# A change to a kernel

A Trainium2 kernel in raw Bass. Each change is traced through the code before it is run; then its result is given, and at the end why.

## The inputs

From the reference program:

~~~python
D_MODEL = 1024
BATCH = 1
SEQ = 512
DEPTH = 2
N_META = 16
GRID_W = 64
EPS = 1e-6
MLA_HEADS = D_MODEL // 128
MLA_NOPE = 64
MLA_ROPE = 32
MLA_V = 64
MLA_Q_RANK = D_MODEL // 4
MLA_KV_RANK = D_MODEL // 8
ROPE_THETA = 10000.0
Q_BLOCK = 128
NAT_HEADS = D_MODEL // 128
NAT_DIM = 64
WIN_ROWS = 8
WIN_COLS = 16
HY_WIDTH = D_MODEL // 2
HY_ORDER = 2
HY_SHORT = 3
HY_BANDS = 16
HY_EMB = 1 + 2 * HY_BANDS
HY_FFN = 64
HY_DIRS = 2
HY_TARGET = 1e-2
HY_MIN_RATE = math.log(1.0 / HY_TARGET) / 1.5
HY_MAX_RATE = math.log(1.0 / HY_TARGET) / 0.3
CF_WIDTH = D_MODEL // 2
CF_KERNEL = 31
MOE_GROUPS = 4
MOE_EXPERTS = 8
MOE_TOPK = 2
MOE_HIDDEN = D_MODEL // 4
A_IN_SIZES = (MLA_Q_RANK, MLA_KV_RANK, MLA_ROPE, NAT_HEADS * NAT_DIM, NAT_HEADS * NAT_DIM, NAT_HEADS * NAT_DIM)
A_OUT_WIDTH = MLA_HEADS * MLA_V + NAT_HEADS * NAT_DIM
C_IN_WIDTH = (HY_ORDER + 1) * HY_WIDTH + 2 * CF_WIDTH
C_OUT_WIDTH = HY_WIDTH + CF_WIDTH
~~~

The reference program's inputs, by name, type and shape:

~~~text
x: float32 [1, 512, 1024]
meta_tokens: float32 [16, 1024]
norm_mix: float32 [2, 1024]
norm_ffn: float32 [2, 1024]
norm_final: float32 [1024]
a_w_in: float32 [1, 1024, 1952]
mla_q_norm: float32 [1, 256]
mla_w_uq: float32 [1, 256, 768]
mla_kv_norm: float32 [1, 128]
mla_w_ukv: float32 [1, 128, 1024]
nat_rpb: float32 [1, 8, 15, 31]
a_w_out: float32 [1, 1024, 1024]
c_w_in: float32 [1, 1024, 2560]
hy_short_w: float32 [1, 3, 1536]
hy_short_b: float32 [1, 1536]
hy_ffn_w1: float32 [1, 33, 64]
hy_ffn_b1: float32 [1, 64]
hy_ffn_w2: float32 [1, 64, 64]
hy_ffn_b2: float32 [1, 64]
hy_ffn_w3: float32 [1, 64, 2048]
hy_sin_freq: float32 [1, 64]
hy_log_decay: float32 [1, 2, 2, 512]
hy_bias: float32 [1, 2, 512]
cf_dw_w: float32 [1, 31, 512]
cf_dw_b: float32 [1, 512]
cf_ln_g: float32 [1, 512]
cf_ln_b: float32 [1, 512]
c_w_out: float32 [1, 1024, 1024]
moe_w_group: float32 [2, 1024, 4]
moe_b_group: float32 [2, 4]
moe_w_router: float32 [2, 4, 1024, 8]
moe_b_router: float32 [2, 4, 8]
moe_w1: float32 [2, 4, 8, 1024, 256]
moe_w3: float32 [2, 4, 8, 1024, 256]
moe_w2: float32 [2, 4, 8, 256, 1024]
~~~

## The kernel

This version passes the check below. Parts that the changes do not touch are left out, as marked.

~~~python
import math
from contextlib import ExitStack
import numpy as np
import concourse.bass as bass
from concourse import mybir
F32 = mybir.dt.float32
I32 = mybir.dt.int32
ALU = mybir.AluOpType
ACT = mybir.ActivationFunctionType
AX = mybir.AxisListType
P = 128
D = 1024
KC = D // P
META = 16
SEQ = 512
T = META + SEQ
HT = T // 2
NT = 5
EPS = 1e-6
HEADS = 8
NOPE, ROPE, VD = 64, 32, 64
QK = NOPE + ROPE
QR, KVR = 256, 128
# ... lines 24 to 30 stand in the diff
HYC = HYW // P
CFK = 31
PAD31 = CFK // 2
HY_EMB, HY_FFN = 33, 64
NFFT = 2 * T
NF = T + 1
FC = 5
# ... lines 38 to 43 left out
def time_cols(t):
    return slice(META + P * t, META + P * t + P) if t < 4 else slice(0, META)
def tile_cols(t):
    return slice(P * t, P * t + rows_of(t))
class Chain:
    def __init__(self, sem):
        self.sem, self.n = sem, 0
    def link(self, eng, ins):
        self.n += 1
        ins.then_inc(self.sem, 1)
        eng.wait_ge(self.sem, self.n)
def build(nc, A):
    top = ExitStack()
    def sem(name):
        return top.enter_context(nc.semaphore(name))
    reused = {}
    def sem_again(name):
        if name not in reused:
            reused[name] = sem(name)
        return reused[name]
    def clear(*sems):
        for s in sems:
            nc.gpsimd.sem_clear(s)
    def scope_alloc(scope):
        def alloc(name, shape, dt=F32):
            return scope.enter_context(nc.sbuf_tensor(name, shape, dt))
        return alloc
    with top:
        sb = scope_alloc(top)
        ps = top.enter_context(nc.psum_tensor("ps", [P, 8, 512], F32))
        flat = ps[:, :, :].rearrange("p a b -> p (a b)")
        def pair(s, rows=slice(0, P)):
            return ps[rows, 2 * s:2 * s + 2, 0:HT]
        def halves(ap):
            return ap.rearrange("p (a b) -> p a b", a=2)
        h = sb("h", [P, NT, D])
        ident = sb("ident", [P, P])
        ones = sb("ones", [P, P])
# ... lines 82 to 110 stand in the diff
            s_tp, s_ea, s_ed = sem_again("norm_turned"), sem_again("norm_act_copied"), sem_again("norm_dve_copied")
            with ExitStack() as scope:
                al = scope_alloc(scope)
                gbc = al(f"{tag}_gbc", [P, D])
                ssq, ms, rt, rs = (al(f"{tag}_{n}", [P, NT]) for n in ("ssq", "ms", "rt", "rs"))
                with nc.Block() as block:
                    @block.sync
                    def _(sp):
                        sp.dma_start(gbc[:, :], gain).then_inc(s_gain, 16)
# ... lines 120 to 155 left out
                    def _(pe):
                        if yT is None:
                            return
                        for t in range(NT):
                            r = rows_of(t)
                            pe.wait_ge(s_xn, t + 1)
                            xc = xn[0:r, t, :].rearrange("p (q c) -> p c q", c=KC)
                            for half in range(2):
                                if t == 4:
                                    pe.wait_ge(s_ed if half else s_ea, 1)
                                bank = (2 * t + half) % 8
                                for c in range(4):
                                    last = pe.transpose(ps[:, bank, c * P:c * P + r], xc[:, 4 * half + c, :], ident[0:r, 0:r])
                                last.then_inc(s_tp, 1)
            clear(s_gain, s_set, s_sq, s_ms, s_rt, s_xn, s_tp, s_ea, s_ed)
# ... lines 171 to 183 stand in the diff
                        for k in range(KC):
                            last = pe.matmul(ps[0:rows_of(t), j % 8, :], chunk(k)[:, cols(t)], wo[:, k, n * 512:(n + 1) * 512],
                                             start=k == 0, stop=k == KC - 1)
# ... lines 187 to 220 stand in the diff
            lat, late, val = al(tag + "later", [P, P]), al(tag + "later_e", [NE, NE]), al(tag + "valid", [P, NT])
            f4, f8, erow, ecol, xrow = al(tag + "f4", [P, 4]), al(tag + "f8", [P, 8]), al(tag + "erow", [P, NE]), \
                al(tag + "ecol", [NE, 1]), al(tag + "xrow", [NE, NX])
# ... lines 224 to 233 left out
            s_ld, s_lg, s_ga, s_ex, s_M, s_cum, s_nt, s_base, s_ind, s_xe = sems(
# ... lines 235 to 239 left out
            with nc.Block() as block:
# ... lines 241 to 244 left out
                def _(sp):
                    for dst, name in loads:
                        sp.dma_start(dst, A[name]).then_inc(s_ld, 16)
# ... lines 248 to 270 left out
                def _(act):
                    act.wait_ge(s_ga, 1)
                    act.activation(g4[:, :, :], m4[:, :, :], ACT.Exp).then_inc(s_ex, 1)
                    act.wait_ge(s_ga, 2)
                    act.activation(col(EE), col(TMP), ACT.Exp).then_inc(s_ex, 1)
                @block.vector
                def _(dve):
# ... lines 278 to 336 left out
                    dve.tensor_scalar(ntb[:, :], ones[0:NE, :], nt[:, 0:1], None, ALU.mult).then_inc(s_nt, 1)
# ... lines 338 to 348 left out
                    for k, (rk, ex, b) in enumerate(((RK0, EX0, B0), (RK1, EX1, B1))):
                        tt(pr[:, :, :], OH[:, k, :, :], ps[:, 7, 0:NE].unsqueeze(1).to_broadcast([P, NT, NE]), ALU.mult)
                        reduce(col(b), pr[:, :, :], ALU.add)
                        ts(col(b), col(b), float(CAP), float((NE - 1) * CAP), ALU.mult, ALU.add)
                        ts(col(ex), col(ex), float(CAP), None, ALU.mult)
                        ts(col(LT), col(rk), float(CAP), None, ALU.is_lt)
                        tt(col(TMP), col(ex), col(b), ALU.subtract)
                        tt(col(TMP), col(TMP), col(LT), ALU.mult)
                        tt(col(TMP), col(TMP), col(b), ALU.add)
                        tt(col(TM2), col(TMP), col(rk), ALU.add)
                        do(dve.tensor_copy(posi[:, k, :], col(TM2)))
# ... lines 360 to 587 stand in the diff
                            dve.scalar_tensor_tensor(out=h[0:r, t, :], in0=yg[0:r, n, :], scalar=gate[0:r, k, t:t + 1],
# ... lines 589 to 598 stand in the diff
            Vn = al("Vn", [P, NT, HEADS * VD])
            with ExitStack() as scope:
                al = scope_alloc(scope)
                yT = al("yT_a", [P, KC, T])
                with ExitStack() as s2:
                    xn = scope_alloc(s2)("xn_a", [P, NT, D])
                    norm_phase("nrm0", A["norm_mix0"], xn, yT)
# ... lines 606 to 610 left out
                s_w = [sem(f"a1_w{j}_loaded") for j in range(R)]
                s_wnv, s_job, s_ea, s_ed = sem("a1_wnv_loaded"), sem("a1_product"), sem("a1_act_copied"), sem("a1_dve_copied")
                with ExitStack() as s2:
# ... lines 614 to 616 left out
                    with nc.Block() as block:
                        @block.sync
                        def _(sp):
                            for j in range(NJ):
                                if j >= R:
                                    sp.wait_ge(s_job, j - R + 1)
                                sp.dma_start(wr[:, j % R, :, :], A["wa"][j]).then_inc(s_w[j % R], 16)
                                if j == R - 1:
                                    sp.dma_start(wnv[:, :, :], A["wnv"]).then_inc(s_wnv, 16)
# ... lines 626 to 652 left out
                        def _(act):
                            for j in range(0, NJ + NT, 2):
                                copy_out(j, act, act.copy, s_ea)
                        @block.vector
                        def _(dve):
                            for j in range(1, NJ + NT, 2):
                                copy_out(j, dve, dve.tensor_copy, s_ed)
                with ExitStack() as s2:
# ... lines 661 to 677 left out
                    with nc.Block() as block:
                        @block.sync
                        def _(sp):
                            for dst, name in ((wuq[:, :, :], "wuq"), (wsw[:, :, :], "wsw"), (wkn[:, :], "wkn"), (wv[:, :], "wv"),
                                              (gl[:, :], "gl"), (rc[:, :], "rope_cos"), (rsn[:, :], "rope_sin")):
                                sp.dma_start(dst, A[name]).then_inc(s_ld, 16)
# ... lines 684 to 707 left out
                        def _(pool):
                            pool.wait_ge(s_kr, 1)
                            for g in range(HEADS):
                                pool.tensor_copy(kT[NOPE:QK, g, :], kr[NOPE:QK, :]).then_inc(s_kc, 1)
                            pool.wait_ge(s_kc, HEADS)
# ... lines 713 to 752 left out
                        def _(act):
                            act.wait_ge(s_ms, 2)
                            act.activation(sq[:, 0:2, :], mr[:, :, :], ACT.Sqrt).then_inc(s_rt, 1)
                            for g in range(HEADS):
                                act.wait_ge(s_q, g + 1)
                                act.copy(halves(qT[0:NOPE, g, :]), pair(2 * (g % 2), slice(0, NOPE))).then_inc(s_qa, 1)
                            for g in range(HEADS + NT):
                                act.wait_ge(s_k, g + 1)
                                if g < HEADS:
                                    act.copy(halves(kT[0:NOPE, g, :]), pair(g % 4, slice(0, NOPE))).then_inc(s_ka, 1)
# ... lines 763 to 770 stand in the diff
                al = scope_alloc(scope)
                Pb = al("Pb", [P, 2, NT, T])
                PT = al("PT", [P, 2, NT, T])
                tb = al("tb", [P, HEADS, 14, GRID_W])
                mk = al("mk", [P, GRID_W])
                mx, ng, sm, rc = (al(f"at_{n}", [P, 10]) for n in ("mx", "ng", "sm", "rc"))
                s_tb, s_bias, s_sc, s_ng, s_ex, s_rc, s_pn, s_tr, s_te, s_pv, s_me = (sem(f"at_{n}") for n in (
                    "table_loaded", "bias_ready", "scores", "max_ready", "exps", "reciprocal", "normed",
                    "turned", "turned_copied", "pv", "merged"))
                s_cl = sem("at_meta_cleared")
# ... lines 781 to 787 left out
                with nc.Block() as block:
                    @block.sync
                    def _(sp):
                        sp.dma_start(tb[:, :, :, :], A["nat_table"]).then_inc(s_tb, 16)
# ... lines 792 to 797 stand in the diff
                            if n < STEPS:
                                g, t = divmod(n, NT)
                                s, r = n % 2, rows_of(t)
                                if n >= 2:
                                    pe.wait_ge(s_ex, n - 1)
                                if g < HEADS:
                                    for k in range(2):
                                        last = pe.matmul(ps[0:r, 2 * s + k, 0:HT], qT[0:QK, g, time_cols(t)],
# ... lines 806 to 814 left out
                                last.then_inc(s_sc, 1)
# ... lines 816 to 841 left out
                    def _(dve):
# ... lines 843 to 847 left out
                        for n in range(STEPS + LAG):
                            if n < STEPS:
# ... lines 850 to 860 left out
                                else:
# ... lines 862 to 870 left out
                                    cols = T if t < 4 else META
# ... lines 872 to 890 left out
                    def _(act):
                        for n in range(STEPS + PVLAG + NT):
                            if n < STEPS:
# ... lines 894 to 898 left out
                                if g < HEADS:
                                    if t == 0 and g >= 2:
                                        act.wait_ge(s_tr, NT * (g - 1))
                                    act.activation(halves(prob(n)), pair(n % 2, slice(0, r)), ACT.Exp, bias=ng[0:r, b:b + 1],
                                                   scale=MLA_SCALE, accum_out=sm[0:r, b:b + 1]).then_inc(s_ex, 1)
                                else:
                                    row = prob(n)[:, 0:T if t < 4 else META]
                                    act.activation(row, row, ACT.Exp, bias=ng[0:r, b:b + 1],
                                                   accum_out=sm[0:r, b:b + 1]).then_inc(s_ex, 1)
                            m = n - LAG - NT
                            if m >= 0 and m % NT == 0 and m // NT < NH:
# ... lines 910 to 912 left out
                                act.copy(halves(mT[o:o + 64, g // 2, :]), pair(3, slice(o, o + 64))).then_inc(s_me, 1)
                    @block.gpsimd
                    def _(pool):
                        for n in range(STEPS):
                            g, t = divmod(n, NT)
                            b = n % 10
# ... lines 919 to 926 stand in the diff
            glu = al("glu", [P, HYC, T + 2 * PAD31])
            cc = al("cc", [P, HYC, T])
            with ExitStack() as scope:
                al = scope_alloc(scope)
                yT = al("yT_c", [P, KC, T])
                with ExitStack() as s2:
                    xn = scope_alloc(s2)("xn_c", [P, NT, D])
# ... lines 934 to 938 left out
                sg = al("c1_sigmoid", [P, 2, T])
                sw = al("short_w", [P, NHY, 3])
                sbias = al("short_b", [P, NHY])
                s_w = [sem(f"c1_w{j}_loaded") for j in range(R)]
                s_ld, s_pad, s_job, s_ea, s_ed, s_cv = (sem(f"c1_{n}") for n in (
                    "short_loaded", "pads_set", "product", "act_copied", "gated", "short_done"))
                with nc.Block() as block:
                    @block.sync
                    def _(sp):
                        sp.dma_start(sw[:, :, :], A["short_w"]).then_inc(s_ld, 16)
                        sp.dma_start(sbias[:, :], A["short_b"]).then_inc(s_ld, 16)
                        for j in range(NJ):
                            if j >= R:
                                sp.wait_ge(s_job, j - R + 1)
                            sp.dma_start(wr[:, j % R, :, :], A["wc"][j]).then_inc(s_w[j % R], 16)
# ... lines 954 to 1009 left out
            with ExitStack() as scope:
# ... lines 1011 to 1013 left out
                CD = al("CD", [P, 2 * FC, HYW])
# ... lines 1015 to 1020 left out
                w3 = al("w3f", [HY_FFN, 4, HYW])
                feat = al("feat", [HY_EMB, T])
                w1 = al("w1f", [HY_EMB, HY_FFN])
                w2 = al("w2f", [HY_FFN, HY_FFN])
# ... lines 1025 to 1034 left out
                s_tp, s_zt, s_sp, s_se, s_ab, s_cx, s_iv, s_z, s_dw = (sem(f"c2_{n}") for n in (
# ... lines 1036 to 1038 left out
                with nc.Block() as block:
# ... lines 1040 to 1044 left out
                    def _(sp):
                        for dst, name in small:
                            sp.dma_start(dst, A[name]).then_inc(s_ld, 16)
                        sp.dma_start(dft[:, :, :], A["dft"]).then_inc(s_ld2, 16)
                        sp.dma_start(idft[:, :, :], A["idft"]).then_inc(s_ld2, 16)
# ... lines 1050 to 1136 left out
                    def _(dve):
# ... lines 1138 to 1163 left out
                        for o in range(2):
# ... lines 1165 to 1181 left out
                            for m in range(FC):
                                bank = 2 * (m % 2)
# ... lines 1184 to 1189 left out
                                C, Dm = CD[:, m, :], CD[:, FC + m, :]
# ... lines 1191 to 1206 left out
            with ExitStack() as scope:
                al = scope_alloc(scope)
                wo = al("wo_c", [P, KC, D])
                s_wo = sem("c5_w_loaded")
                with ExitStack() as s2:
# ... lines 1212 to 1216 left out
                    with nc.Block() as block:
                        @block.sync
                        def _(sp):
                            sp.dma_start(lg[:, :, :], A["ln_gb"]).then_inc(s_ld, 16)
                            load_out_weights(sp, wo, A["c_w_out"], s_wo)
                        @block.tensor
                        def _(pe):
                            for n in range(2):
                                for c in range(HYC):
                                    last = pe.matmul(ps[:, n, 0:HT], ones[:, :], cc[:, c, n * HT:(n + 1) * HT], start=c == 0, stop=c == HYC - 1)
                            last.then_inc(s_s1, 1)
                            pe.wait_ge(s_sq, 1)
                            for n in range(2):
                                for c in range(HYC):
                                    last = pe.matmul(ps[:, 2 + n, 0:HT], ones[:, :], sq[:, c, n * HT:(n + 1) * HT], start=c == 0, stop=c == HYC - 1)
                            last.then_inc(s_s2, 1)
                        @block.vector
                        def _(dve):
# ... lines 1235 to 1238 left out
                            dve.tensor_tensor(sq[:, :, :], cc[:, :, :], cc[:, :, :], ALU.mult).then_inc(s_sq, 1)
# ... lines 1240 to 1243 left out
                            dve.tensor_tensor(cc[:, :, :], cc[:, :, :], bc, ALU.mult).then_inc(s_xc, 1)
                        @block.scalar
                        def _(act):
                            act.wait_ge(s_ms, 1)
                            act.activation(rt[:, :], mu[:, :], ACT.Sqrt).then_inc(s_rt, 1)
                            act.wait_ge(s_ld, 16)
                            act.wait_ge(s_xc, 1)
                            for c in range(HYC):
# ... lines 1252 to 1259 stand in the diff
            s_out = sem("output_stored")
            with nc.Block() as block:
                @block.sync
                def _(sp):
                    for t in range(4):
                        sp.dma_start(A["out"][0, P * t:P * t + P, :], xn[:, t, :]).then_inc(s_out, 16)
                    sp.wait_ge(s_out, 64)
# ... lines 1267 to 1272 stand in the diff
    c, s = np.cos(ang), np.sin(ang)
    t["rope_cos"] = np.tile(np.concatenate([c, c]), (4, 1))
    t["rope_sin"] = np.tile(np.concatenate([-s, s]), (4, 1))
# ... lines 1276 to 1310 left out
def lay_out(x):
    a = dict(tables())
    by_chunk = lambda w: w.reshape(P, KC, -1, P).transpose(2, 0, 1, 3)
    cols = lambda v: v.reshape(-1, P).T
# ... lines 1315 to 1334 left out
    half, qc = np.divmod(np.arange(P), GRID_W)
# ... lines 1336 to 1371 left out
~~~

## The check

Each version is built for the chip and then run in the instruction-level simulator with its race detector on. The run must end, and the outputs must be finite and agree with the reference within bounds. A version can fail by a data race, a semaphore race, a deadlock, NaN or inf, wrong values, a read of memory that it has not written, or a refusal by the build. The simulator fills memory that was never written with NaN and refuses most reads of bytes that still belong to an earlier tile.

## Change 1, to the kernel above

~~~diff
--- before.py
+++ after.py
@@ -24,7 +24,8 @@
 WIN_ROWS, WIN_COLS, GRID_W = 8, 16, 64
 GROUPS, EXPERTS, HID = 4, 8, 256
 NE = GROUPS * EXPERTS
-CAP = 96
+CAP = 64
+RING = 4
 NX = (2 * T - 1) // CAP
 SLOTS = (NE + NX) * CAP
 HYW = 512
@@ -82,29 +83,23 @@
         dve_chain, act_chain = Chain(sem("dve_chain")), Chain(sem("act_chain"))
         xs = nc.dram_tensor("xs_rows", [SLOTS, D], F32).ap()
         ys = nc.dram_tensor("ys_rows", [SLOTS, D], F32).ap()
-        s_in, s_one, s_zero, s_clear = sem("inputs_loaded"), sem("ones_set"), sem("zeros_set"), sem("slots_cleared")
-        with ExitStack() as scope:
-            zeros = scope_alloc(scope)("zeros", [CAP, D])
-            with nc.Block() as block:
-                @block.sync
-                def _(sp):
-                    sp.dma_start(h[:, 0:4, :], A["x"].rearrange("b (t p) d -> p (b t) d", p=P)).then_inc(s_in, 16)
-                    sp.dma_start(h[0:META, 4, :], A["meta_tokens"]).then_inc(s_in, 16)
-                    sp.dma_start(ident[:, :], A["ident"]).then_inc(s_in, 16)
-                    sp.wait_ge(s_in, 48)
-                @block.vector
-                def _(dve):
-                    dve.memset(zeros[:, :], 0.0).then_inc(s_zero, 1)
-                    dve.memset(ones[:, :], 1.0).then_inc(s_one, 1)
-                    dve.wait_ge(s_one, 1)
-                @block.scalar
-                def _(act):
-                    act.wait_ge(s_zero, 1)
-                    for n in range(SLOTS // CAP):
-                        act.dma_start(xs[n * CAP:(n + 1) * CAP, :], zeros[:, :]).then_inc(s_clear, 16)
-                    for n in range(NE, NE + NX):
-                        act.dma_start(ys[n * CAP:(n + 1) * CAP, :], zeros[:, :]).then_inc(s_clear, 16)
-                    act.wait_ge(s_clear, 16 * (NE + 2 * NX))
+        s_in, s_one, s_clear = sem("inputs_loaded"), sem("ones_set"), sem("slots_cleared")
+        with nc.Block() as block:
+            @block.sync
+            def _(sp):
+                sp.dma_start(h[:, 0:4, :], A["x"].rearrange("b (t p) d -> p (b t) d", p=P)).then_inc(s_in, 16)
+                sp.dma_start(h[0:META, 4, :], A["meta_tokens"]).then_inc(s_in, 16)
+                sp.dma_start(ident[:, :], A["ident"]).then_inc(s_in, 16)
+                sp.wait_ge(s_in, 48)
+            @block.vector
+            def _(dve):
+                dve.memset(ones[:, :], 1.0).then_inc(s_one, 1)
+                dve.wait_ge(s_one, 1)
+        def clear_slots(eng):
+            rows = [xs[n:n + P, :] for n in range(0, SLOTS, P)] + [ys[n:n + P, :] for n in range(NE * CAP, SLOTS, P)]
+            for r in rows:
+                eng.dma_start(r, A["zeros"]).then_inc(s_clear, 16)
+            eng.wait_ge(s_clear, 16 * len(rows))
         def norm_phase(tag, gain, xn, yT):
             s_gain, s_set, s_sq, s_ms, s_rt, s_xn = (sem_again(f"norm_{n}") for n in (
                 "gain_loaded", "ssq_set", "squares_summed", "mean_ready", "root_ready", "xn_ready"))
@@ -171,13 +166,16 @@
         def load_out_weights(sp, wo, w, s_wo):
             for k in range(KC):
                 sp.dma_start(wo[:, k, :], w[k * P:(k + 1) * P, :]).then_inc(s_wo, 16)
-        def out_phase(tag, chunk, wo, s_wo, cols):
+        def out_phase(tag, chunk, wo, s_wo, cols, tiles, prefetch):
             s_job, s_add = sem(f"{tag}_product"), sem(f"{tag}_added")
             with nc.Block() as block:
+                @block.sync
+                def _(sp):
+                    prefetch(sp)
                 @block.tensor
                 def _(pe):
                     pe.wait_ge(s_wo, 16 * KC)
-                    for j in range(2 * NT):
+                    for j in range(2 * tiles):
                         t, n = divmod(j, 2)
                         if j >= 8:
                             pe.wait_ge(s_add, j - 7)
@@ -187,34 +185,51 @@
                         last.then_inc(s_job, 1)
                 @block.vector
                 def _(dve):
-                    for j in range(2 * NT):
+                    for j in range(2 * tiles):
                         t, n = divmod(j, 2)
                         r = rows_of(t)
                         hh = h[0:r, t, n * 512:(n + 1) * 512]
                         dve.wait_ge(s_job, j + 1)
                         dve.tensor_tensor(hh, hh, ps[0:r, j % 8, :], ALU.add).then_inc(s_add, 1)
-                    dve.wait_ge(s_add, 2 * NT)
-        def moe_phase(L):
+                    dve.wait_ge(s_add, 2 * tiles)
+        def expert_weights(L, ring_scope):
             W = [A[n][L].rearrange("g e a b -> (g e) a b") for n in ("moe_w1", "moe_w3", "moe_w2")]
             W1, W3 = (w.rearrange("e (p c) f -> e p c f", c=KC) for w in W[0:2])
             W2 = W[2].rearrange("e (p c) n -> e p c n", c=2)
+            def ral(name, shape):
+                return ring_scope.enter_context(nc.sbuf_tensor(f"m{L}_{name}", shape, F32, side="right"))
+            w1, w3, w2 = ral("w1", [P, RING, KC, HID]), ral("w3", [P, RING, KC, HID]), ral("w2", [P, RING, 2, D])
+            s_w13 = [sem_again(f"moe_w13_{r}") for r in range(RING)]
+            s_w2 = [sem_again(f"moe_w2_{r}") for r in range(RING)]
+            def load_w13(sp, e, r, sm=None):
+                sp.dma_start(w1[:, r, :, :], W1[e]).then_inc(sm or s_w13[r], 16)
+                sp.dma_start(w3[:, r, :, :], W3[e]).then_inc(sm or s_w13[r], 16)
+            def load_w2(sp, e, r, sm=None):
+                sp.dma_start(w2[:, r, :, :], W2[e]).then_inc(sm or s_w2[r], 16)
+            def prefetch(sp):
+                for r in range(RING):
+                    load_w13(sp, r, r)
+                    load_w2(sp, r, r)
+            return w1, w3, w2, s_w13, s_w2, load_w13, load_w2, prefetch
+        def moe_phase(L, weights, ring_scope, tiles):
             tag = f"m{L}_"
             def sems(*names):
                 return [sem_again("moe_" + n) for n in names]
             with ExitStack() as moe:
                 al = scope_alloc(moe)
-                xn = al(tag + "xn", [P, NT, D])
                 gate = al(tag + "gate", [P, 2, NT])
                 posi = al(tag + "posi", [P, 2, NT], I32)
                 xe = al(tag + "extra", [1, NX + 1], I32)
                 with ExitStack() as scope:
                     al = scope_alloc(scope)
+                    xn = al(tag + "xn", [P, NT, D])
                     yT = al(tag + "yT", [P, KC, T])
                     norm_phase(f"nrm{2 * L + 1}", A[f"norm_ffn{L}"], xn, yT)
                     route_phase(L, tag, sems, al, yT, gate, posi, xe)
-                scatter_phase(tag, xn, posi)
-                expert_phase(tag, sems, W1, W3, W2, xe)
-                combine_phase(tag, sems, gate, posi)
+                    scatter_phase(tag, xn, posi, tiles)
+                expert_phase(tag, sems, weights, xe)
+                ring_scope.close()
+                combine_phase(tag, sems, gate, posi, tiles)
         def route_phase(L, tag, sems, al, yT, gate, posi, xe):
             NL = GROUPS + NE
             wr, br = al(tag + "wr", [P, KC, NL]), al(tag + "br", [P, NL])
@@ -360,228 +375,222 @@
                     dve.wait_ge(s_xe, 1)
                     do(dve.tensor_copy(xe[:, :], ps[0:1, 6, 0:NX + 1]))
             clear(s_ld, s_lg, s_ga, s_ex, s_M, s_cum, s_nt, s_base, s_ind, s_xe)
-        def scatter_phase(tag, xn, posi):
+        def scatter_phase(tag, xn, posi, tiles):
             s_sc = sem(tag + "rows_scattered")
             with nc.Block() as block:
                 @block.gpsimd
                 def _(pool):
-                    for t in range(NT):
+                    for t in range(tiles):
                         for k in range(2):
                             r = rows_of(t)
                             pool.indirect_dma_start(xs[:, :], bass.IndirectOffsetOnAxis(posi[0:r, k, t:t + 1], 0),
                                                     xn[0:r, t, :], None).then_inc(s_sc, 16)
-                    pool.wait_ge(s_sc, 2 * NT * 16)
-        def expert_phase(tag, sems, W1, W3, W2, xe):
+                    pool.wait_ge(s_sc, 2 * tiles * 16)
+        def expert_phase(tag, sems, weights, xe):
+            w1, w3, w2, s_w13, s_w2, load_w13, load_w2, _ = weights
             with ExitStack() as scope:
                 al = scope_alloc(scope)
-                w1, w3 = al(tag + "w1", [P, 2, KC, HID]), al(tag + "w3", [P, 2, KC, HID])
-                w2 = al(tag + "w2", [P, 2, 2, D])
-                xg = al(tag + "xg", [CAP, 2, D])
+                xg = al(tag + "xg", [CAP, RING, D])
                 xgT = al(tag + "xgT", [P, KC, CAP])
-                sg, hd = al(tag + "sg", [CAP, HID]), al(tag + "hd", [CAP, HID])
+                sg, hd = al(tag + "sg", [P, HID]), al(tag + "hd", [CAP, HID])
                 hT = al(tag + "hT", [P, 2, CAP])
-                yb = al(tag + "yb", [CAP, 2, D])
-                s_w13 = list(sems("w13_0", "w13_1"))
-                s_w2 = list(sems("w2_0", "w2_1"))
-                s_x = list(sems("x_0", "x_1"))
-                s_yo = list(sems("y_out_0", "y_out_1"))
-                s_tx, s_txc, s_ab, s_sg, s_hd, s_th, s_thc, s_y, s_ya, s_yd = sems(
+                yb = al(tag + "yb", [P, 2, D // 2])
+                s_x = sems(*(f"x_{r}" for r in range(RING)))
+                s_yo = sems("y_out_0", "y_out_1")
+                s_tx, s_txc, s_ab, s_sg, s_hd, s_th, s_thc, s_y, s_yd = sems(
                     "x_turned", "xT_copied", "hidden_products", "silu_done", "hidden_ready", "hidden_turned", "hT_copied",
-                    "y_product", "y_act_copied", "y_dve_copied")
+                    "y_product", "y_copied")
                 s_ew, s_ex, s_eo = sems("extra_weights", "extra_x", "extra_y_out")
-                C = slice(0, CAP)
-                def turn_x(pe, u):
-                    xc = xg[:, u, :].rearrange("p (q c) -> p c q", c=KC)
+                s_turning, = sems("turning")
+                C, UP = slice(0, CAP), slice(CAP, 2 * CAP)
+                Q = NE // RING
+                def turn_x(pe, r, value, sm=None):
+                    pe.wait_ge(sm or s_x[r], value)
+                    pe.sem_inc(s_turning, 1)
+                    xc = xg[:, r, :].rearrange("p (q c) -> p c q", c=KC)
                     for c in range(KC):
-                        last = pe.transpose(ps[:, c // 4, (c % 4) * CAP:(c % 4 + 1) * CAP], xc[:, c, :], ident[C, C])
+                        last = pe.transpose(ps[:, 0, c * CAP:(c + 1) * CAP], xc[:, c, :], ident[C, C])
                     last.then_inc(s_tx, 1)
-                def hidden(pe, w, bank, u):
+                def hidden(pe, r, bank):
                     for c in range(KC):
-                        last = pe.matmul(ps[C, bank, 0:HID], xgT[:, c, :], w[:, u, c, :], start=c == 0, stop=c == KC - 1)
-                    return last
-                def turn_hidden(pe):
+                        pe.matmul(ps[C, bank, 0:HID], xgT[:, c, :], w1[:, r, c, :], start=c == 0, stop=c == KC - 1)
+                        last = pe.matmul(ps[UP, bank, 0:HID], xgT[:, c, :], w3[:, r, c, :], start=c == 0, stop=c == KC - 1)
+                    last.then_inc(s_ab, 1)
+                def turn_hidden(pe, value):
+                    pe.wait_ge(s_hd, value)
+                    pe.sem_inc(s_turning, 1)
                     hc = hd[:, :].rearrange("p (q c) -> p c q", c=2)
                     for c in range(2):
-                        last = pe.transpose(ps[:, 4, c * CAP:(c + 1) * CAP], hc[:, c, :], ident[C, C])
+                        last = pe.transpose(ps[:, 1, c * CAP:(c + 1) * CAP], hc[:, c, :], ident[C, C])
                     last.then_inc(s_th, 1)
-                def output(pe, u):
-                    for n in range(2):
-                        for c in range(2):
-                            last = pe.matmul(ps[C, 5 + n, :], hT[:, c, :], w2[:, u, c, n * 512:(n + 1) * 512], start=c == 0, stop=c == 1)
+                def output(pe, r):
+                    for c in range(2):
+                        pe.matmul(ps[C, 5, :], hT[:, c, :], w2[:, r, c, 0:512], start=c == 0, stop=c == 1)
+                        last = pe.matmul(ps[UP, 5, :], hT[:, c, :], w2[:, r, c, 512:D], start=c == 0, stop=c == 1)
                     last.then_inc(s_y, 1)
-                def pe_step(pe, e, q, u, first=False, last=False):
+                def pe_step(pe, e, q, r, last=False):
                     pe.wait_ge(s_txc, e + 1)
-                    pe.wait_ge(s_w13[u], 32 * (q + 1))
-                    if not first:
-                        pe.wait_ge(s_hd, e)
-                    hidden(pe, w1, 2, u)
-                    if not first:
-                        turn_hidden(pe)
-                    hidden(pe, w3, 3, u).then_inc(s_ab, 1)
+                    pe.wait_ge(s_w13[r], 32 * (q + 1))
+                    hidden(pe, r, 2 + r % 2)
+                    turn_hidden(pe, e)
                     if not last:
-                        pe.wait_ge(s_x[1 - u], 16 * (q + 1 + u))
-                        turn_x(pe, 1 - u)
-                    if not first:
-                        pe_output(pe, e, q - 1 + u, 1 - u)
-                def pe_output(pe, e, q, u):
+                        n = (r + 1) % RING
+                        turn_x(pe, n, 16 * (q + (2 if n == 0 else 1)))
+                    pe_output(pe, e, q if r else q - 1, (r - 1) % RING)
+                def pe_output(pe, e, q, r):
                     pe.wait_ge(s_thc, e)
-                    pe.wait_ge(s_w2[u], 16 * (q + 1))
-                    pe.wait_ge(s_ya, e)
+                    pe.wait_ge(s_w2[r], 16 * (q + 1))
                     pe.wait_ge(s_yd, e)
-                    output(pe, u)
+                    output(pe, r)
                 def copy_xT(act, e):
                     act.wait_ge(s_tx, e + 1)
-                    act.copy(xgT[:, :, :].rearrange("p (a c) n -> p a (c n)", a=2), ps[:, 0:2, 0:4 * CAP]).then_inc(s_txc, 1)
-                def silu(act, e):
+                    act.copy(xgT[:, :, :].rearrange("p c n -> p (c n)"), ps[:, 0, :]).then_inc(s_txc, 1)
+                def silu(act, e, bank):
                     act.wait_ge(s_ab, e + 1)
-                    act.activation(sg[:, :], ps[C, 2, 0:HID], ACT.Silu).then_inc(s_sg, 1)
-                def hide(dve, e):
+                    act.activation(sg[UP, :], ps[C, bank, 0:HID], ACT.Silu).then_inc(s_sg, 1)
+                def store_y(act, e, u, sm):
+                    act.wait_ge(s_yd, e + 2)
+                    for n, part in enumerate((C, UP)):
+                        act.dma_start(slot_rows(ys, e)[:, n * 512:(n + 1) * 512], yb[part, u, :]).then_inc(sm, 16)
+                def hide(dve, e, bank):
                     dve.wait_ge(s_sg, e + 1)
-                    dve.tensor_tensor(hd[:, :], sg[:, :], ps[C, 3, 0:HID], ALU.mult).then_inc(s_hd, 1)
+                    dve.tensor_tensor(hd[:, :], sg[UP, :], ps[UP, bank, 0:HID], ALU.mult).then_inc(s_hd, 1)
                 def copy_hT(dve, e):
                     dve.wait_ge(s_th, e + 1)
-                    dve.tensor_copy(hT[:, :, :].rearrange("p a b -> p (a b)"), ps[:, 4, 0:2 * CAP]).then_inc(s_thc, 1)
-                def load_w13(sp, e, u, sm):
-                    sp.dma_start(w1[:, u, :, :], W1[e]).then_inc(sm, 16)
-                    sp.dma_start(w3[:, u, :, :], W3[e]).then_inc(sm, 16)
-                def load_w2(sp, e, u, sm):
-                    sp.dma_start(w2[:, u, :, :], W2[e]).then_inc(sm, 16)
+                    dve.tensor_copy(hT[:, :, :].rearrange("p a b -> p (a b)"), ps[:, 1, 0:2 * CAP]).then_inc(s_thc, 1)
+                def copy_y(dve, e, u):
+                    dve.wait_ge(s_y, e + 1)
+                    dve.tensor_copy(yb[:, u, :], ps[:, 5, :]).then_inc(s_yd, 1)
                 def slot_rows(buf, e):
                     return buf[bass.ds(e * CAP, CAP), :]
                 with nc.Block() as block:
                     @block.sync
                     def _(sp):
-                        def load_x(e, u, sm):
-                            sp.dma_start(xg[:, u, :], slot_rows(xs, e)).then_inc(sm, 16)
-                        for e in range(2):
-                            load_x(e, e, s_x[e])
-                            load_w13(sp, e, e, s_w13[e])
-                            load_w2(sp, e, e, s_w2[e])
-                        with sp.Fori(0, NE // 2 - 1) as i:
-                            for u in range(2):
-                                sp.wait_ge(s_tx, 2 * i + u + 1)
-                                load_x(2 * i + 2 + u, u, s_x[u])
-                                sp.wait_ge(s_ab, 2 * i + u + 1)
-                                load_w13(sp, 2 * i + 2 + u, u, s_w13[u])
-                                sp.wait_ge(s_y, 2 * i + u + 1)
-                                load_w2(sp, 2 * i + 2 + u, u, s_w2[u])
+                        def load_x(e, r, sm):
+                            sp.dma_start(xg[:, r, :], slot_rows(xs, e)).then_inc(sm, 16)
+                        for r in range(RING):
+                            load_x(r, r, s_x[r])
+                        with sp.Fori(0, Q - 1) as i:
+                            for r in range(RING):
+                                e = RING * i + RING + r
+                                sp.wait_ge(s_tx, RING * i + r + 1)
+                                load_x(e, r, s_x[r])
+                                sp.wait_ge(s_ab, RING * i + r + 1)
+                                load_w13(sp, e, r)
+                                sp.wait_ge(s_y, RING * i + r + 1)
+                                load_w2(sp, e, r)
                         n_extra = sp.value_load(xe[0:1, 0:1], min_val=0, max_val=NX)
                         with sp.If(n_extra > 0):
-                            with sp.Fori(0, n_extra) as j:
-                                sp.wait_ge(s_y, NE + j)
-                                load_x(NE + j, 0, s_ex)
-                                e = sp.value_load(xe[0:1, bass.ds(j + 1, 1)], min_val=0, max_val=NE - 1)
-                                load_w13(sp, e, 0, s_ew)
-                                load_w2(sp, e, 0, s_ew)
+                            sp.wait_ge(s_y, NE - RING + 1)
+                            e = sp.value_load(xe[0:1, 1:2], min_val=0, max_val=NE - 1)
+                            load_x(NE, 0, s_ex)
+                            load_w13(sp, e, 0, s_ew)
+                            load_w2(sp, e, 0, s_ew)
+                            with sp.If(n_extra > 1):
+                                with sp.Fori(1, n_extra) as j:
+                                    sp.wait_ge(s_y, NE + j)
+                                    e = sp.value_load(xe[0:1, bass.ds(j + 1, 1)], min_val=0, max_val=NE - 1)
+                                    load_x(NE + j, 0, s_ex)
+                                    load_w13(sp, e, 0, s_ew)
+                                    load_w2(sp, e, 0, s_ew)
+                            with sp.Else():
+                                sp.nop()
                     @block.tensor
                     def _(pe):
-                        pe.wait_ge(s_x[0], 16)
-                        turn_x(pe, 0)
-                        pe_step(pe, 0, 0, 0, first=True)
-                        with pe.Fori(0, NE // 2 - 1) as i:
-                            pe_step(pe, 2 * i + 1, i, 1)
-                            pe_step(pe, 2 * i + 2, i + 1, 0)
-                        pe_step(pe, NE - 1, NE // 2 - 1, 1, last=True)
-                        pe.wait_ge(s_hd, NE)
-                        turn_hidden(pe)
-                        pe_output(pe, NE, NE // 2 - 1, 1)
+                        turn_x(pe, 0, 16)
+                        pe.wait_ge(s_txc, 1)
+                        pe.wait_ge(s_w13[0], 32)
+                        hidden(pe, 0, 2)
+                        turn_x(pe, 1, 16)
+                        with pe.Fori(0, Q - 1) as i:
+                            for k in range(RING):
+                                r = (k + 1) % RING
+                                pe_step(pe, RING * i + k + 1, i + (k + 1) // RING, r)
+                        for e in range(NE - RING + 1, NE):
+                            pe_step(pe, e, Q - 1, e % RING, last=e == NE - 1)
+                        turn_hidden(pe, NE)
+                        pe_output(pe, NE, Q - 1, RING - 1)
                         n_extra = pe.value_load(xe[0:1, 0:1], min_val=0, max_val=NX)
                         with pe.If(n_extra > 0):
                             with pe.Fori(0, n_extra) as j:
+                                turn_x(pe, 0, 16 * (j + 1), s_ex)
+                                pe.wait_ge(s_txc, NE + j + 1)
                                 pe.wait_ge(s_ew, 48 * (j + 1))
-                                pe.wait_ge(s_ex, 16 * (j + 1))
-                                turn_x(pe, 0)
-                                pe.wait_ge(s_txc, NE + j + 1)
-                                hidden(pe, w1, 2, 0)
-                                hidden(pe, w3, 3, 0).then_inc(s_ab, 1)
-                                pe.wait_ge(s_hd, NE + j + 1)
-                                turn_hidden(pe)
+                                hidden(pe, 0, 2)
+                                turn_hidden(pe, NE + j + 1)
                                 pe.wait_ge(s_thc, NE + j + 1)
-                                pe.wait_ge(s_ya, NE + j + 1)
                                 pe.wait_ge(s_yd, NE + j + 1)
                                 output(pe, 0)
-                    def copy_y(eng, copy, e, u, half, done):
-                        eng.wait_ge(s_y, e + 1)
-                        copy(yb[:, u, half * 512:(half + 1) * 512], ps[C, 5 + half, :]).then_inc(done, 1)
                     @block.scalar
                     def _(act):
-                        act.sem_inc(s_ya, 1)
-                        copy_xT(act, 0)
-                        def act_step(e, q, u, first=False, last=False):
-                            silu(act, e)
+                        def act_step(e, r, last=False):
+                            act.wait_ge(s_hd, e)
+                            silu(act, e, 2 + r % 2)
                             if not last:
                                 copy_xT(act, e + 1)
-                            if not first:
-                                copy_prev(e, q - 1 + u, 1 - u)
-                        def store_y(e, u, sm):
-                            act.wait_ge(s_ya, e + 2)
-                            act.wait_ge(s_yd, e + 2)
-                            act.dma_start(slot_rows(ys, e), yb[:, u, :]).then_inc(sm, 16)
-                        def copy_prev(e, q, u, waits=True):
-                            if waits:
-                                act.wait_ge(s_yo[u], 16 * q)
-                            copy_y(act, act.copy, e - 1, u, 0, s_ya)
-                            store_y(e - 1, u, s_yo[u])
-                        act_step(0, 0, 0, first=True)
-                        silu(act, 1); copy_xT(act, 2); copy_prev(1, 0, 0, False)
-                        silu(act, 2); copy_xT(act, 3); copy_prev(2, 0, 1, False)
-                        with act.Fori(1, NE // 2 - 1) as i:
-                            act_step(2 * i + 1, i, 1)
-                            act_step(2 * i + 2, i + 1, 0)
-                        act_step(NE - 1, NE // 2 - 1, 1, last=True)
-                        copy_prev(NE, NE // 2 - 1, 1)
+                            store_y(act, e - 1, (r - 1) % 2, s_yo[(r - 1) % 2])
+                        copy_xT(act, 0)
+                        silu(act, 0, 2)
+                        copy_xT(act, 1)
+                        with act.Fori(0, Q - 1) as i:
+                            for k in range(RING):
+                                act_step(RING * i + k + 1, (k + 1) % RING)
+                        for e in range(NE - RING + 1, NE):
+                            act_step(e, e % RING, last=e == NE - 1)
+                        store_y(act, NE - 1, 1, s_yo[1])
                         for u in range(2):
-                            act.wait_ge(s_yo[u], 16 * (NE // 2))
+                            act.wait_ge(s_yo[u], 16 + 32 * (NE // 2))
                         n_extra = act.value_load(xe[0:1, 0:1], min_val=0, max_val=NX)
                         with act.If(n_extra > 0):
                             with act.Fori(0, n_extra) as j:
                                 copy_xT(act, NE + j)
-                                silu(act, NE + j)
-                                copy_y(act, act.copy, NE + j, 0, 0, s_ya)
-                                store_y(NE + j, 0, s_eo)
-                                act.wait_ge(s_eo, 16 * (j + 1))
+                                act.wait_ge(s_hd, NE + j)
+                                silu(act, NE + j, 2)
+                                store_y(act, NE + j, 0, s_eo)
+                                act.wait_ge(s_eo, 32 * (j + 1))
                     @block.vector
                     def _(dve):
                         dve.sem_inc(s_yd, 1)
-                        def dve_step(e, q, u, waits=True):
+                        for u in range(2):
+                            dve.sem_inc(s_yo[u], 16)
+                        hide(dve, 0, 2)
+                        with dve.Fori(0, Q - 1) as i:
+                            for k in range(RING):
+                                e = RING * i + k + 1
+                                copy_hT(dve, e - 1)
+                                hide(dve, e, 2 + (k + 1) % 2)
+                                dve.wait_ge(s_yo[k % 2], 16 + 32 * (RING // 2 * i + k // 2))
+                                copy_y(dve, e - 1, k % 2)
+                        for e in range(NE - RING + 1, NE + 1):
                             copy_hT(dve, e - 1)
-                            hide(dve, e)
-                            if waits:
-                                dve.wait_ge(s_yo[1 - u], 16 * (q - 1 + u))
-                            copy_y(dve, dve.tensor_copy, e - 1, 1 - u, 1, s_yd)
-                        hide(dve, 0)
-                        dve_step(1, 0, 1, False)
-                        dve_step(2, 1, 0, False)
-                        with dve.Fori(1, NE // 2 - 1) as i:
-                            dve_step(2 * i + 1, i, 1)
-                            dve_step(2 * i + 2, i + 1, 0)
-                        dve_step(NE - 1, NE // 2 - 1, 1)
-                        copy_hT(dve, NE - 1)
-                        dve.wait_ge(s_yo[1], 16 * (NE // 2 - 1))
-                        copy_y(dve, dve.tensor_copy, NE - 1, 1, 1, s_yd)
+                            if e < NE:
+                                hide(dve, e, 2 + e % 2)
+                            dve.wait_ge(s_yo[(e - 1) % 2], 16 + 32 * ((e - 1) // 2))
+                            copy_y(dve, e - 1, (e - 1) % 2)
                         n_extra = dve.value_load(xe[0:1, 0:1], min_val=0, max_val=NX)
                         with dve.If(n_extra > 0):
                             with dve.Fori(0, n_extra) as j:
-                                hide(dve, NE + j)
+                                hide(dve, NE + j, 2)
                                 copy_hT(dve, NE + j)
-                                copy_y(dve, dve.tensor_copy, NE + j, 0, 1, s_yd)
-            clear(*s_w13, *s_w2, *s_x, *s_yo, s_tx, s_txc, s_ab, s_sg, s_hd, s_th, s_thc, s_y, s_ya, s_yd, s_ew, s_ex, s_eo)
-        def combine_phase(tag, sems, gate, posi):
+                                copy_y(dve, NE + j, 0)
+            clear(*s_w13, *s_w2, *s_x, *s_yo, s_tx, s_txc, s_ab, s_sg, s_hd, s_th, s_thc, s_y, s_yd, s_ew, s_ex, s_eo,
+                  s_turning)
+        def combine_phase(tag, sems, gate, posi, tiles):
             with ExitStack() as scope:
-                yg = scope_alloc(scope)(tag + "yg", [P, 2 * NT, D])
+                yg = scope_alloc(scope)(tag + "yg", [P, 2 * tiles, D])
                 s_add, = sems("rows_added")
-                s_g = [sem(f"{tag}gather{n}") for n in range(2 * NT)]
+                s_g = [sem(f"{tag}gather{n}") for n in range(2 * tiles)]
                 with nc.Block() as block:
                     @block.gpsimd
                     def _(pool):
-                        for n in range(2 * NT):
+                        for n in range(2 * tiles):
                             t, k = divmod(n, 2)
                             r = rows_of(t)
                             pool.indirect_dma_start(yg[0:r, n, :], None, ys[:, :],
                                                     bass.IndirectOffsetOnAxis(posi[0:r, k, t:t + 1], 0)).then_inc(s_g[n], 16)
                     @block.vector
                     def _(dve):
-                        for n in range(2 * NT):
+                        for n in range(2 * tiles):
                             t, k = divmod(n, 2)
                             r = rows_of(t)
                             dve.wait_ge(s_g[n], 16)
@@ -589,10 +598,13 @@
                                                      in1=h[0:r, t, :], op0=ALU.mult, op1=ALU.add).then_inc(s_add, 1)
                             dve.wait_ge(s_add, n + 1)
             clear(s_add)
-        with ExitStack() as attn:
-            al = scope_alloc(attn)
+        with ExitStack() as last:
+          al = scope_alloc(last)
+          mT = al("mT", [P, KC, T])
+          with ExitStack() as attn:
             qkT = al("qkT", [P, 2 * HEADS, T])
             qT, kT = qkT[:, 0:HEADS, :], qkT[:, HEADS:2 * HEADS, :]
+            al = scope_alloc(attn)
             Vm = al("Vm", [P, NT, HEADS * VD])
             nqT = al("nqT", [P, 4, T])
             nkT = al("nkT", [P, 4, T])
@@ -763,8 +775,6 @@
                                 else:
                                     t = g - HEADS
                                     act.copy(Vm[0:rows_of(t), t, :], ps[0:rows_of(t), 2 * (g % 4), :]).then_inc(s_ka, 1)
-            al = scope_alloc(attn)
-            mT = al("mT", [P, KC, T])
             wo = qkT[:, :, :].rearrange("p a b -> p (a b)")[:, 0:KC * D].rearrange("p (k n) -> p k n", k=KC)
             s_wo = sem("a4_w_loaded")
             with ExitStack() as scope:
@@ -792,6 +802,7 @@
                         sp.dma_start(mk[:, :], A["nat_mask"]).then_inc(s_tb, 16)
                         sp.wait_ge(s_sc, HEADS * NT)
                         load_out_weights(sp, wo, A["a_w_out"], s_wo)
+                        clear_slots(sp)
                     @block.tensor
                     def _(pe):
                         for n in range(STEPS + PVLAG + NT):
@@ -919,8 +930,10 @@
                             row = prob(n)[:, 0:T if g < HEADS or t < 4 else META]
                             pool.wait_ge(s_rc, n + 1)
                             pool.tensor_scalar(row, row, rc[0:rows_of(t), b:b + 1], None, ALU.mult).then_inc(s_pn, 1)
-            out_phase("a4", lambda k: mT[:, k, :], wo, s_wo, tile_cols)
-        moe_phase(0)
+          ring = ExitStack()
+          weights = expert_weights(0, ring)
+          out_phase("a4", lambda k: mT[:, k, :], wo, s_wo, tile_cols, NT, weights[-1])
+        moe_phase(0, weights, ring, NT)
         with ExitStack() as conv:
             al = scope_alloc(conv)
             hy = al("hy", [P, 3 * HYC, T])
@@ -1252,8 +1265,10 @@
                                 act.activation(cc[:, c, :], cc[:, c, :], ACT.Silu, bias=lg[:, 1, c:c + 1],
                                                scale=lg[:, 0, c:c + 1]).then_inc(s_out, 1)
                             act.wait_ge(s_out, HYC)
-                out_phase("c5", lambda k: hy[:, k, :] if k < HYC else cc[:, k - HYC, :], wo, s_wo, time_cols)
-        moe_phase(1)
+                ring = ExitStack()
+                weights = expert_weights(1, ring)
+                out_phase("c5", lambda k: hy[:, k, :] if k < HYC else cc[:, k - HYC, :], wo, s_wo, time_cols, NT - 1, weights[-1])
+        moe_phase(1, weights, ring, NT - 1)
         with ExitStack() as scope:
             xn = scope_alloc(scope)("xn_out", [P, NT, D])
             norm_phase("nrm4", A["norm_final"], xn, None)
@@ -1267,6 +1282,7 @@
 def tables():
     t = {}
     t["ident"] = np.eye(P, dtype=np.float32)
+    t["zeros"] = np.zeros((P, D))
     pos = np.arange(T, dtype=np.float32)
     inv = (np.float32(10000.0) ** (-np.arange(0, ROPE, 2, dtype=np.float32) / ROPE)).astype(np.float32)
     ang = (inv[:, None] * pos[None, :]).astype(np.float32)
~~~

### Trace

1. Hunks in order.
 - `CAP` 96→64 and `RING = 4`, which alter `NX` and `SLOTS`.
 - The start block loses the `zeros` tile and its clears; `clear_slots` copies `A["zeros"]` into `xs` and `ys`.
 - `out_phase` gains a `sync` body and `tiles`.
 - `expert_weights` allocates `w1`, `w3`, `w2` with `side="right"`; `moe_phase` moves `xn` into the inner scope.
 - `scatter_phase` and `combine_phase` take `tiles`.
 - `expert_phase` is rewritten: banks 0, 1, 2/3, 5, partition halves `C` and `UP`, four `s_x`, `s_w13`, `s_w2`.
 - Attention: `mT` and `qkT` go into scope `last`; `clear_slots(sp)` is called; layer 1 uses `NT - 1`; `tables` gains `zeros`.

2. Sizes. `NX` = 1055 // 64 = 16, `SLOTS` = 48·64 = 3072. `clear_slots` makes 24 slices of `xs` and, from row 2048, 8 of `ys`: all 128 rows, none running over. It waits for 16·32 = 512, the full total. `sp` does this in the attention block, before layer 0's scatter. Layer 1 meets stale finite rows.

3. Does routing survive the new `CAP`? A rank of 64 gives `(NE-1)*CAP + b*CAP + 64`, the first row of extra slot b, and a rank below 64 gives `ex*CAP + rk`. The count of extras and the tables of width `NX` are in left-out lines. `np.zeros((P, D))` is float64 where it is made; any conversion in `lay_out` is left out too.

4. Is `wo`, a view of `qkT`, freed before `out_phase`? `attn` is closed there. However, `qkT = al(...)` stands above `al = scope_alloc(attn)`, so it belongs to `last`, as does `mT`. Both outlive the call.

5. Space. The ring is 3·32768 = 98304 bytes. At a4: 98304 + h 20480 + 1024 + `mT` 16896 + `qkT` 33792 = 170496. At c5: 98304 + 21504 + `hy` 25344 + `glu` 8928 + `cc` 8448 + `wo` 32768 = 195296, against about 212992, so some 17 KiB stay free. Attention itself held `mT` before. In the projection phases `mT` is new: 109568 with the long-lived tiles plus `yT_a` 16896 makes 126464, leaving some 86 KB; the full total cannot be formed.

6. Does prefetch overwrite anything live? It is issued in the block after the attention or layer-norm block, whose tiles have been released. Within MoE all other tiles grow from the left. `ring_scope.close()` follows the expert block. The `s_w13` and `s_w2` counts carry across blocks and are cleared only at the end of `expert_phase`, long before layer 1 prefetches.

7. Ring counts on `sp`. Prefetch puts 32 and 16 on each slot. `Fori(0, 7)` loads e = 4..31. Trip i=0, r=0: `s_tx`≥1 frees `xg[0]`, `s_ab`≥1 frees `w1` and `w3`, `s_y`≥1 frees `w2`. PE waits: `pe_step` 4 has q=1, r=0, `s_w13[0]`≥64, then turns slot 1 at 16·2; `pe_output` takes `s_w2[3]`≥16 for expert 3. At e=28 q=7; 29 to 31 follow outside the loop. Each wait is the slot's full total, since a refill needs the previous use finished, so early DMA increments cannot satisfy it.

8. PSUM halves. `hidden` interleaves groups at `ps[C, bank]` and `ps[UP, bank]`, both opening with `start`. Does one start clear the other's bits? The Trainium skill gives the zero region as the bank times the quadrants written: quadrants 0 and 1 against 2 and 3. They stay separate, and two column tiles may share a bank. `output` does likewise in bank 5. Transposes fill 8·64 = 512 columns of bank 0, exactly one bank.

9. Banks 2 and 3. `hidden(e)` overwrites what `hide(e-2)` read. It waits `s_txc`≥e+1, posted by `copy_xT(e)` in `act_step(e-1)`, after `act.wait_ge(s_hd, e-1)`. That value means `hide(e-2)` is complete. For e=2, `act_step(1)` waits `s_hd`≥1. No engine touches the bank PE is writing.

10. Bank 0: `turn_x(e+1)` follows `s_txc`≥e+1. `xgT`: `copy_xT(e+1)` waits `s_tx`≥e+2, posted by transposes behind `hidden(e)`; the skill has matmuls complete in program order. Bank 1: `turn_hidden(e)` waits `s_hd`≥e, and `hide(e-1)` sits behind `copy_hT(e-2)` on DVE. That leaves the SBUF tiles: `hd` is rewritten after `copy_hT` waited `s_th`, `hT` after the `turn_hidden` behind `output(e-2)`, and `sg` after `s_hd`≥e.

11. `yb` and `s_yo`. DVE seeds `s_yo[u]` with 16 and `s_yd` with 1. Expert 0: PE needs `s_yd`≥1, `copy_y` needs `s_yo[0]`≥16, and the store needs `s_yd`≥2. The two stores add 32. Expert 2 waits 48, expert 31 waits 16+32·15. ACT finally waits 528 = 16+32·16. At each such wait no later store can have been issued, because a store needs the copy behind that wait. `s_turning` has no waiter and is cleared after the block.

12. Is there a cycle? PE step 1 needs `s_hd`≥1, then turns x2, then outputs expert 0 on `s_thc`≥1. ACT in step 1 does silu(1), `copy_xT(2)`, store 0. DVE does `copy_hT(0)`, `hide(1)`, `copy_y(0)`; `hide(1)` needs only silu(1) and `hidden(1)`, both earlier. Step 31 skips the turn on PE and the copy on ACT alike.

13. Operand forms. Silu reads partitions 0-63 and writes 64-127; `hide` has one SBUF and one PSUM input, both starting at 64, and writes `hd` at 0. `copy_y` covers all 128 partitions in fp32. One PSUM input each, and 32-aligned quadrant starts.

14. Extras. `sp` waits `s_y`≥29, so expert 28, slot 0, is finished; its first loads make `s_ex` 16 and `s_ew` 48. Later trips wait `s_y`≥32+j. Could `copy_y(32)` overwrite `yb[0]` during store 30? Its `s_y`≥33 passes through `copy_xT(32)`, behind ACT's full `s_yo` waits. Between extras, `s_eo`≥32(j+1) does this.

15. Layer 1 with four tiles. `time_cols` puts meta at t=4, and the output stores t=0..3. Tile 4 of `h` stays finite and is still normed and routed, but neither scattered nor gathered. Rows reserved for it hold old finite data, and a row does not mix with others.

16. Forecast: no ordering fault appears on the printed lines. The riskiest new access is refilling the weight ring, closed by `sp.wait_ge(s_ab, ...)` and `sp.wait_ge(s_y, ...)`; the bank reuse is closed by `act.wait_ge(s_hd, e)`. What remains is unseen: the dtype of `zeros`, the right-side allocator, a few more semaphores. A pass is expected.

Verdict before the run: it passes the check (chance of passing: 77 in 100).

### Result

The version passed the check.

## Why change 1 passed

A near version failed with a data race:

~~~text
RaceCondition: Single-core race (core 0)
WRITE(m0_hd) without proper synchronization with prior op READ(m0_hd) which is PE instruction #1324, but this WRITE is only synchronized with PE instructions through #1323.
Prior Instruction I-4131 :  PE Matmult out=[dt.float32@ps_set+512:[[4096, 128], [1, 64]]] in=[dt.float32@ident_set:[[128, 64], [1, 64]], dt.float32@m0_hd_set:[[256, 64], [2, 128]]] start_tensor_calc=True stop_tensor_calc=True is_transpose=True tile_size=(64, 128) tile_position=(0, 0) 
[cut]
~~~

From that version to this one:

~~~diff
--- before.py
+++ after.py
@@ -558,12 +558,12 @@
                             for k in range(RING):
                                 e = RING * i + k + 1
+                                copy_hT(dve, e - 1)
                                 hide(dve, e, 2 + (k + 1) % 2)
-                                copy_hT(dve, e - 1)
                                 dve.wait_ge(s_yo[k % 2], 16 + 32 * (RING // 2 * i + k // 2))
                                 copy_y(dve, e - 1, k % 2)
                         for e in range(NE - RING + 1, NE + 1):
+                            copy_hT(dve, e - 1)
                             if e < NE:
                                 hide(dve, e, 2 + e % 2)
-                            copy_hT(dve, e - 1)
                             dve.wait_ge(s_yo[(e - 1) % 2], 16 + 32 * ((e - 1) // 2))
                             copy_y(dve, e - 1, (e - 1) % 2)
~~~

The place most likely to break is the single-buffered `hd`. In `pe_step` PE runs `hidden(pe, r, 2 + r % 2)` and then `turn_hidden(pe, e)`, whose transposes read `hd` for expert e-1. `hide(dve, e, ...)` overwrites `hd`, and its own wait, `dve.wait_ge(s_sg, e + 1)`, reaches back through silu(e) and `s_ab` only to the last matmul of `hidden`, the step before those transposes.

What orders the write after the reads is `copy_hT(dve, e - 1)` placed ahead of `hide`: its `dve.wait_ge(s_th, e)`, with e - 1 as argument, is met only by the increment on the second transpose.

The near version had the two calls in the opposite order. Its message names a read of `m0_hd` by a transpose into `ps` offset 512, which is bank 1, so `turn_hidden`; the write is `hide`'s, the only instruction that writes `hd`, and it is synchronized "only" through PE #1323, one short of the read #1324, likely the last `hidden` matmul. The deciding rule, that a write needs a wait reaching the earlier read on another engine, comes from the message; the code supplies the waits. The prologue's `hide(dve, 0, 2)` has no earlier reader within the phase.

The trace in hindsight. The forecast was right, for the true reason. Step 10 decided it: "`hd` is rewritten after `copy_hT` waited `s_th`". It gives this one clause among several, while step 16 names the weight ring as the riskiest access; the near version shows `hd` was a closer call.

Recounted and agreeing: 16, 3072, 512, 170496, 195296, 126464, 64, 528 and 29. Steps 3, 5 and 15 rest partly on left-out lines, as does the closing doubt in step 16. The pass settles, for the simulator and the build, the `zeros` dtype, the right-side allocation, the semaphore number and the projection-phase space; it does not show a chip run (not run).

To carry over. When calls on one engine are reordered around a single-buffered tile, check for each overwrite which wait reaches past the other engine's last read of that tile; a wait on an earlier instruction of that engine, as `s_sg` gives here through `s_ab`, is not enough.
